# A change to a kernel

A Trainium2 kernel in raw Bass. Each change is traced through the code before it is run; then its result is given, and at the end why.

## The inputs

From the reference program:

~~~python
D_MODEL = 1024
BATCH = 1
SEQ = 256
DEPTH = 2
DEC_BATCH = 1
DEC_SEQ = 64
PAST_LEN = 512
CHUNK = 64
N_A_LAYERS = DEPTH // 2
N_B_LAYERS = DEPTH - N_A_LAYERS
N_DENSE = (DEPTH + 1) // 2
N_MOE = DEPTH // 2
GDN_HEADS = 8
GDN_DK = 128
GDN_DV = 128
GDN_QK_W = GDN_HEADS * GDN_DK
GDN_V_W = GDN_HEADS * GDN_DV
GDN_CONV_DIM = 2 * GDN_QK_W + GDN_V_W
GDN_IN_W = GDN_CONV_DIM + GDN_V_W + 2 * GDN_HEADS
CONV_W = 4
FOX_HEADS = 16
FOX_HEAD_DIM = D_MODEL // FOX_HEADS
FOX_W = FOX_HEADS * FOX_HEAD_DIM
KV_PROJ_W = 2 * FOX_W + FOX_HEADS
Q_BLOCK = 128
D_FF = 2816
N_EXPERTS = 8
TOP_K = 2
D_FF_EXPERT = 2816
NORM_EPS = 1e-6
kernel_name = "yoco_gdn_fox_stream_step"
~~~

The reference program's inputs, by name, type and shape:

~~~text
x_prompt: float32 [1, 256, 1024]
x_sample: float32 [1, 64, 1024]
c_prompt: float32 [1, 1024]
c_sample: float32 [1, 1024]
cache_k: float32 [1, 512, 16, 64]
cache_v: float32 [1, 512, 16, 64]
cache_logf: float32 [1, 512, 16]
state_delta: float32 [1, 1, 8, 128, 128]
state_conv: float32 [1, 1, 3, 3072]
ada_w: float32 [2, 1024, 6144]
ada_b: float32 [2, 6144]
pre_mix_g: float32 [2, 1024]
post_mix_g: float32 [2, 1024]
pre_ffn_g: float32 [2, 1024]
post_ffn_g: float32 [2, 1024]
gdn_w_in: float32 [1, 1024, 4112]
gdn_conv_w: float32 [1, 4, 3072]
gdn_a_log: float32 [1, 8]
gdn_dt_bias: float32 [1, 8]
gdn_o_gain: float32 [1, 128]
gdn_w_out: float32 [1, 1024, 1024]
kv_norm_g: float32 [1024]
kv_ada_w: float32 [1024, 2048]
kv_ada_b: float32 [2048]
kv_w: float32 [1024, 2064]
kv_b_f: float32 [16]
fox_w_q: float32 [1, 1024, 1024]
fox_w_o: float32 [1, 1024, 1024]
ffn_w_gate: float32 [1, 1024, 2816]
ffn_w_up: float32 [1, 1024, 2816]
ffn_w_down: float32 [1, 2816, 1024]
moe_router_w: float32 [1, 1024, 8]
moe_router_b: float32 [1, 8]
moe_w_gate: float32 [1, 8, 1024, 2816]
moe_w_up: float32 [1, 8, 1024, 2816]
moe_w_down: float32 [1, 8, 2816, 1024]
~~~

## The kernel

This version passes the check below. Parts that the changes do not touch are left out, as marked.

~~~python
import numpy as np
import concourse.bass as bass
import concourse.mybir as mybir
from concourse.alu_op_type import AluOpType as ALU
from contextlib import ExitStack
F32 = mybir.dt.float32
F32R = mybir.dt.float32r
I32 = mybir.dt.int32
U32 = mybir.dt.uint32
ACT = mybir.ActivationFunctionType
AX = mybir.AxisListType
P = 128
D = 1024
KT = D // P
TP, TS = 256, 64
T = TP + TS
STREAMS = ((0, TP), (TP, TS))
TOKEN_TILES = ((0, 128), (128, 128), (256, 64))
PAST = 512
H, DK = 8, 128
GC = 2 * H + H // 2
QKV_T = 3 * H
GDN_IN = 4 * D + 2 * H
CONV = 4
FH, FD = 16, 64
FF = 2816
FT = FF // P
NE = 8
EPS = 1e-6
SLAB = 2048
RAW = 6
SPL = 3
# ... lines 33 to 35 left out
LOG_EXP = "natural_log_exp_and_others"
C_AT = 6
N_ADA = 6 * KT
# ... lines 39 to 44 stand in the diff
    def take(self, count):
        before = self.n
        self.n += count
        return before
class Serial:
    def __init__(self, sem):
        self.sem, self.n = sem, 0
    def on(self, eng):
        def run(ins):
            ins.then_inc(self.sem, 1)
            self.n += 1
            eng.wait_ge(self.sem, self.n)
# ... lines 57 to 59 left out
def hbm_outputs(nc):
    out, order = {}, []
# ... lines 62 to 85 left out
        _, name, k0, kts, c0, n = UP[j]
# ... lines 87 to 90 left out
def slab_list(i):
    slabs, first = [], {}
# ... lines 93 to 113 left out
    for e in range(NE):
        for j in range(EXPERT_SLABS):
            slabs.append(moe_parts(i, e, j))
    return slabs, first
def ada_slabs(i):
    def wide(w, c0, c1):
        w = w.rearrange("(k p) n -> p k n", p=P)
# ... lines 121 to 131 stand in the diff
    return order
class Kernel:
    def __init__(self, nc, ctx, i, o):
        self.nc, self.ctx, self.i, self.o = nc, ctx, i, o
        self.slabs, self.first = slab_list(i)
# ... lines 137 to 141 left out
        self.place = {item: p for p, item in enumerate(self.ring)}
        sb = self.sb
        self.raw = sb("raw", [P, RAW, SLAB])
        self.x_flat, self.y_flat = sb("xT", [P, 3 * D]), sb("yT", [P, 3 * D])
        self.xT, self.yT = (t[:, 0:KT * T].rearrange("p (k n) -> p k n", k=KT) for t in (self.x_flat, self.y_flat))
# ... lines 147 to 152 left out
        self.mod = sb("mod", [P, 2 * N_ADA + 2 * KT, 2])
        self.vec_b = sb("vec_b", [P, 89])
        self.coef = sb("coef", [P, KT, 2])
# ... lines 156 to 159 left out
        self.ps = [ctx.enter_context(nc.psum_tensor(f"bank{b}", [P, 512], F32)) for b in range(8)]
        self.raw_full = [self.sem(f"raw_full{s}") for s in range(RAW)]
# ... lines 162 to 164 left out
        self.ada_full = [self.sem(f"ada_full{s}") for s in range(2 * SPL)]
        self.ada_read = self.sem("ada_read")
        self.ada_copied, self.ada_turned, self.ada_kept = self.sem("ada_copied"), self.sem("ada_turned"), self.sem("ada_kept")
        self.dve_chain = Serial(self.sem("dve_chain"))
        self.act_chain = Serial(self.sem("act_chain"))
# ... lines 170 to 175 stand in the diff
        self.ada_sum = self.x_flat[:, KT * T + T + 120:KT * T + T + 128]
        self.mask = self.y_flat[:, KT * T:KT * T + 2 * P]
        self.stores = [self.sem("stores")]
# ... lines 179 to 182 left out
    def sb(self, name, shape, dt=F32):
        return self.ctx.enter_context(self.nc.sbuf_tensor(name, shape, dt))
    def sem(self, name):
        return self.ctx.enter_context(self.nc.semaphore(name))
# ... lines 187 to 196 left out
    def slot(self, n):
        return self.at(n) % RAW
# ... lines 199 to 201 left out
    def load_next(self, sp):
# ... lines 203 to 210 left out
        else:
            for words, cols, kts, src in self.slabs[n]:
                width = sum(part[1] for part in self.slabs[n])
                sp.dma_start(self.slab_view(self.raw, p % RAW, words, cols, kts, width), src).then_inc(full, 16)
        self.loaded += 1
    def load_through(self, sp, p):
        while self.loaded <= min(p, len(self.ring) - 1):
            self.load_next(sp)
# ... lines 219 to 228 left out
    def split_hi(self, act, n):
        words = self.used(n)
        act.wait_ge(self.raw_full[self.slot(n)], self.full_count(n))
        if n >= SPL:
            act.wait_ge(self.split_read, n - SPL + 1)
        act.activation(self.halves_of(n)[0][:, 0:words], self.raw[:, self.slot(n), 0:words], ACT.Copy).then_inc(self.hi_ready, 1)
    def split_lo(self, dve, n):
        words = self.used(n)
        dve.wait_ge(self.raw_full[self.slot(n)], self.full_count(n))
        dve.wait_ge(self.hi_ready, n + 1)
        w_hi, w_lo = self.halves_of(n)
        dve.tensor_tensor(w_lo[:, 0:words], self.raw[:, self.slot(n), 0:words], w_hi[:, 0:words], ALU.subtract).then_inc(self.raw_split, 1)
# ... lines 241 to 248 left out
    def ada_load(self, sp, n):
        if n >= 2 * SPL:
            sp.wait_ge(self.ada_read, n - 2 * SPL + 1)
        sp.dma_start(self.ada_ring[n % (2 * SPL)], self.ada_src[n]).then_inc(self.ada_full[n % (2 * SPL)], 16)
    def ada_tile(self, n):
        if ("ada", n) in self.place:
            return self.raw[:, self.place["ada", n] % RAW, :].rearrange("p (k n) -> p k n", n=512)
        return self.ada_ring[n % (2 * SPL)]
    def ada_arrived(self, pe, n):
        if ("ada", n) in self.place:
# ... lines 259 to 265 stand in the diff
        self.ada_first = groups[0]
        self.ada_total = len(groups) * (ADA_GROUP + 1)
        self.ada_done = {"pe": 0, "act": 0, "dve": 0}
    def ada_unit(self, eng, count):
        for _ in range(min(count, self.ada_total - self.ada_done[eng])):
            g, j = divmod(self.ada_done[eng], ADA_GROUP + 1)
# ... lines 272 to 276 left out
    def ada_pe(self, pe, count=1):
        for g, j, n in self.ada_unit("pe", count):
            if j < ADA_GROUP:
                self.ada_arrived(pe, n)
                if j == 0 and g:
                    pe.wait_ge(self.ada_kept, g)
                block, half = divmod(j, 2)
                for q in range(KT // 2):
                    last = pe.matmul(self.ada_banks(g)[0][32 * q:32 * q + 32, :],
                                     self.c_pad[:, half * (KT // 2) + q, C_AT - 2 * block:C_AT - 2 * block + 32],
                                     self.ada_tile(n)[:, q, :], start=(j == 0), stop=(j == ADA_GROUP - 1))
                last.then_inc(self.ada_read, 1)
            else:
                pe.wait_ge(self.ada_copied, g + 1)
                for q in range(4):
                    last = pe.matmul(self.ada_banks(g)[1][:, 8 * q:8 * q + 8], self.ada_rows[:, q * P:(q + 1) * P], self.ada_sum[:],
                                     start=True, stop=True)
                last.then_inc(self.ada_turned, 1)
    def ada_act(self, act, count=1):
        for g, j, n in self.ada_unit("act", count):
            if j == ADA_GROUP:
                act.wait_ge(self.ada_read, n)
                act.activation(self.ada_rows[:], self.ada_banks(g)[0][:], ACT.Copy).then_inc(self.ada_copied, 1)
    def ada_dve(self, dve, count=1):
        for g, j, n in self.ada_unit("dve", count):
            if j == ADA_GROUP:
                dve.wait_ge(self.ada_turned, g + 1)
                tiles = slice(16 * ADA_ORDER[g], 16 * ADA_ORDER[g] + 16)
                mod = self.mod[:, tiles, :].rearrange("p (j q) s -> p q j s", q=4)
# ... lines 306 to 311 stand in the diff
        return pe.matmul(out, w_lo, x_hi, start=False, stop=stop)
    def store(self, eng, q, dst, src):
        eng.dma_start(dst, src).then_inc(self.stores[q], 16)
        self.n_store[q] += 16
    def x_normed(self, kt, s):
        return self.ps[1 + kt // 2][:, kt % 2 * TP:kt % 2 * TP + TP] if s == 0 else self.ps[5][:, kt * TS:(kt + 1) * TS]
    def gain(self, name, layer=0):
        c = self.GAINS[name] + KT * layer
        return self.vec_b[:, c:c + KT]
# ... lines 321 to 323 left out
SH_M, SC_M, GT_M, SH_F, SC_F, GT_F = range(6)
KV_MOD = N_ADA
def setup_phase(k):
    nc, i = k.nc, k.i
    x_tok = k.y_tok
# ... lines 329 to 335 stand in the diff
            nc.semaphore("small_in") as small_in, nc.semaphore("const_ready") as const_ready, \
            nc.semaphore("turned") as turned, nc.semaphore("copied") as copied, \
            nc.semaphore("c_cleared") as cleared, nc.semaphore("c_ready") as cond_ready, nc.Block() as block:
        conds, first, loads, late = [], [], [], []
        k.late = late
        def rows(dst, src):
            loads.append((dst, src))
# ... lines 343 to 353 left out
        for n, name in enumerate(("pre_mix_g", "post_mix_g", "pre_ffn_g", "post_ffn_g")):
            cond(rows_b[16 * n:16 * n + 16], i[name].rearrange("l (r c) -> (l r) c", c=P))
        cond(rows_b[64:72], i["kv_norm_g"].rearrange("(r c) -> r c", c=P))
        cond(rows_b[72:73], i["gdn_o_gain"])
# ... lines 358 to 365 stand in the diff
        other(k.b_router[:], i["moe_router_b"][0].partition_broadcast(P))
        other(k.b_forget[:], i["kv_b_f"].partition_broadcast(P))
        for dst, name in ((k.a_log, "gdn_a_log"), (k.dt_bias, "gdn_dt_bias")):
            for c in range(2):
# ... lines 370 to 390 stand in the diff
            pool.memset(k.ones[:], 1.0)
            pool.memset(k.eps[:], EPS)
            pool.memset(k.ident[:], 0.0)
# ... lines 394 to 401 left out
            for n in range(6):
                size = 1 << n
                m = masks[:, n, :].rearrange("p (j r) -> p j r", r=2 * size)
                blocks, first, low = P // (2 * size), (size, 0)[n == 0], (1, -1)[n == 0]
# ... lines 406 to 408 left out
                run(pool.affine_select(out=m, in_=m, compare_op=ALU.is_ge, fill=0.0, base=first + size - 1,
                                       pattern=[[2 * size, blocks], [0, 2 * size]], channel_multiplier=-1))
                last = pool.affine_select(out=m, in_=m, compare_op=ALU.is_ge, fill=0.0, base=(size - 1, -size)[n == 0],
                                          pattern=[[0, blocks], [-low, 2 * size]], channel_multiplier=0)
            last.then_inc(const_ready, 1)
# ... lines 414 to 420 stand in the diff
                    last = pe.transpose(k.ps[6 + n % 2][:, q * width:(q + 1) * width], src, k.ident[0:src.shape[0], 0:src.shape[0]])
                last.then_inc(turned, 1)
            pe.wait_ge(const_ready, 1)
# ... lines 424 to 444 stand in the diff
            for dst, src in conds:
                act.dma_start(dst, src).then_inc(rows_in, 16)
            for dst, src in first:
                act.dma_start(dst, src).then_inc(first_in, 16)
            for dst, src in loads:
                act.dma_start(dst, src).then_inc(small_in, 16)
            act.wait_ge(copied, 1)
# ... lines 452 to 457 left out
            for t, (t0, nt) in enumerate(TOKEN_TILES):
                last = act.activation(row_squares[0:nt, :], x_tok[0:nt, t, :], ACT.Square, accum_out=ss[0:nt, t:t + 1])
                if t < 2:
                    run(last)
# ... lines 462 to 471 stand in the diff
            dve.memset(k.c_pad[:], 0.0).then_inc(cleared, 1)
            dve.wait_ge(const_ready, 1)
            run = k.dve_chain.on(dve)
            for rs in (slice(0, TS), slice(TS, P)):
                last = dve.tensor_copy(k.tri_half[rs, :], k.tri_incl[rs, rs])
            run(last)
# ... lines 478 to 503 stand in the diff
        self.residual, self.rstd = residual, k.rstd
        self.k_coef = k.coef_next if residual else k.coef
        take = {n: s.take for n, s in k.sig.items()}
# ... lines 507 to 515 left out
    def ready(self, pe, kt):
        pe.wait_ge(self.k.sig["lo"].sem, self.lo0 + kt + 1)
    def high_ready(self, pe, kt):
        pe.wait_ge(self.k.sig["hi"].sem, self.hi0 + kt + 1)
    def scaled(self, pe, kt):
        sig = self.k.sig
# ... lines 522 to 527 left out
    def scale_act(self, act, kt):
        k, sig = self.k, self.k.sig
        act.wait_ge(sig["times"].sem, self.timed(kt))
        for s, (c0, n) in enumerate(STREAMS):
            last = act.activation(k.yT[:, kt, c0:c0 + n], k.yT[:, kt, c0:c0 + n], ACT.Identity,
                                  scale=self.k_coef[:, kt, s:s + 1], bias=self.shift[:, kt, s:s + 1])
        last.then_inc(sig["by_act"].sem, 1)
    def scale_dve(self, dve, kt):
        k, sig = self.k, self.k.sig
# ... lines 537 to 549 left out
    def coefs(self, dve):
        k = self.k
        k.dve_chain.on(dve)(dve.tensor_scalar(self.k_coef[:], self.scale, 1.0, None, ALU.add))
        dve.tensor_tensor(self.k_coef[:], self.k_coef[:], self.gain.unsqueeze(2).to_broadcast([P, KT, 2]), ALU.mult).then_inc(k.sig["coef"].sem, 1)
    def early_act(self, act):
        act.wait_ge(self.k.sig["coef"].sem, self.coef0 + 1)
        for kt in range(self.n_act):
# ... lines 557 to 561 left out
        dve.wait_ge(self.k.sig["coef"].sem, self.coef0 + 1)
        for kt in range(self.n_act, KT):
            self.scale_dve(dve, kt)
    def act(self, act):
        k, sig = self.k, self.k.sig
        act.wait_ge(sig["coef"].sem, self.coef0 + 1)
# ... lines 568 to 577 left out
        for kt in range(1, KT):
# ... lines 579 to 583 left out
    def dve(self, dve):
        k, sig = self.k, self.k.sig
        run = k.dve_chain.on(dve)
        def low(kt):
            if self.hi is not None:
                dve.wait_ge(sig["hi"].sem, self.hi0 + kt + 1)
                dve.tensor_tensor(self.lo[:, kt, :], k.yT[:, kt, :], self.hi[:, kt, :], ALU.subtract).then_inc(sig["lo"].sem, 1)
# ... lines 591 to 602 left out
        dve.wait_ge(sig["coef"].sem, self.coef0 + 1)
        for kt in range(self.n_act, KT):
            self.scale_dve(dve, kt)
        for kt in range(4, KT):
# ... lines 607 to 620 left out
        self.k, self.src, self.hi, self.lo = k, src, hi, lo
        self.hi0, self.lo0 = k.sig["hi"].take(KT), k.sig["lo"].take(KT)
# ... lines 623 to 627 left out
        for kt in range(KT):
            act.activation(self.hi[:, kt, :], self.src[:, kt, :], ACT.Copy).then_inc(self.k.sig["hi"].sem, 1)
    def dve(self, dve):
        for kt in range(KT):
            dve.wait_ge(self.k.sig["hi"].sem, self.hi0 + kt + 1)
            dve.tensor_tensor(self.lo[:, kt, :], self.src[:, kt, :], self.hi[:, kt, :], ALU.subtract).then_inc(self.k.sig["lo"].sem, 1)
def mixed_phase(k, n0, n_slabs, n_k, x_hi, x_lo, gate, gain, sums, renewal, row_out=None, modulation=False):
    nc, sig = k.nc, k.sig
# ... lines 636 to 638 left out
    take = {n: sig[n].take for n in sig}
# ... lines 640 to 646 left out
    with nc.Block() as block:
# ... lines 648 to 656 left out
                sp.wait_ge(sig["copied"].sem, copied0 + QKV_T // 4)
# ... lines 658 to 666 left out
        def _(pe):
# ... lines 668 to 681 left out
            def aside(s, step):
# ... lines 683 to 685 left out
            dense_tiles(k, pe, n0, n_slabs, n_k, x_hi, x_lo, k.ps[0:6], bank_free, half_done=sig["part"].sem, aside=aside)
# ... lines 687 to 689 left out
            pe.matmul(sum_bank, k.ones[:], k.squares[:, (KT - 1) % 2, :], start=False, stop=True).then_inc(sig["part"].sem, 1)
# ... lines 691 to 694 left out
            pe.matmul(grown_bank, k.ones[:], grown_sum, start=True, stop=True).then_inc(sig["part"].sem, 1)
            modulate(2)
        @block.scalar
        def _(act):
            def stats(t):
                bank = k.ps[t % 6]
                if t == KT - 2:
                    act.wait_ge(sig["part"].sem, part0 + 1)
# ... lines 703 to 722 left out
            act.wait_ge(sig["coef"].sem, coef0 + 1)
# ... lines 724 to 731 left out
            act.wait_ge(sig["part"].sem, part0 + 2)
# ... lines 733 to 759 left out
            dve.tensor_tensor(k.coef[:], gate, gain.unsqueeze(2).to_broadcast([P, KT, 2]), ALU.mult).then_inc(sig["coef"].sem, 1)
# ... lines 761 to 769 left out
                        dve.tensor_copy(row_out[rows, q // 4, :], k.ps[6 + q // 4][rows, :]).then_inc(sig["copied"].sem, 1)
# ... lines 771 to 778 left out
            dve.wait_ge(sig["part"].sem, part0 + 3)
# ... lines 780 to 810 left out
        for half, q in steps:
# ... lines 812 to 826 left out
def conv_phase(k, h32, h_hi, h_lo, qkv, z_silu, last_rows, lnb, g):
    nc, n0, n_slabs = k.nc, k.first["w_in"], 16
    scale, shift = k.mod_tiles(0, SC_M), k.mod_tiles(0, SH_M)
    hi_done, lo_done = k.sig["hi"].sem, k.sig["lo"].sem
    hi0, lo0 = k.sig["hi"].take(KT), k.sig["lo"].take(KT)
    scaled, scaled0 = k.sig["scaled"].sem, k.sig["scaled"].take(KT)
    with nc.sbuf_tensor("xp", [P, 4, T + 6], F32) as xp, nc.sbuf_tensor("conv_acc", [P, 2, T + 3], F32) as acc, \
            nc.semaphore("z_ready") as z_ready, \
            nc.semaphore("xp_ready") as xp_ready, nc.semaphore("xp_ctx") as xp_ctx, nc.semaphore("conv_done") as conv_done, \
            nc.semaphore("conv_step") as conv_step, nc.semaphore("silu_done") as silu_done, \
            nc.semaphore("rows_kept") as rows_kept, nc.sbuf_tensor("gate_a", [P, 2, GC], F32) as ta, \
            nc.semaphore("ba_done") as ba_done, nc.semaphore("a_ready") as a_ready, nc.semaphore("exp_ready") as exp_ready, \
# ... lines 839 to 843 left out
        def _(sp):
            for n in range(n0 + 3, n0 + n_slabs):
                if n == n0 + RAW + 1:
                    for dst, src in k.late:
                        sp.dma_start(dst, src).then_inc(k.late_in, 16)
                k.load_through(sp, k.at(n))
        @block.tensor
        def _(pe):
            def bank_free(tile):
                if tile - 6 >= QKV_T:
                    pe.wait_ge(z_ready, tile - 5 - QKV_T)
                elif tile >= 6:
                    pe.wait_ge(xp_ready, tile - 5)
            def gate_products(s, step):
                if not GATES_AT <= s < GATES_AT + 2:
                    return
                n = 2 * KT * (s - GATES_AT) + step
                group, kt = divmod(n, KT)
                if n == 0:
                    pe.wait_ge(k.late_in, 16 * len(k.late))
                if group < 2:
                    c = group
                    last = pe.matmul(psum[:, :, H * c:H * c + H], h32[:, kt, P * c:P * c + P], wba[:, kt, :, :], start=(kt == 0),
                                     stop=(kt == KT - 1))
                else:
                    part = group - 2
                    rows, hs = slice(TS * part, TS * part + TS), slice(4 * part, 4 * part + 4)
# ... lines 871 to 878 stand in the diff
        def _(act):
            def silu(t):
                act.wait_ge(conv_done, t + 1)
                act.activation(qkv[:, t, 0:TP], acc[:, t % 2, 0:TP], ACT.Silu)
                act.activation(qkv[:, t, TP:T], acc[:, t % 2, TP + 3:T + 3], ACT.Silu).then_inc(silu_done, 1)
            def finish(s):
                act.wait_ge(k.split_read, n0 + s + 1)
                for t in (2 * s, 2 * s + 1):
                    bank = k.ps[t % 6]
                    if t < QKV_T:
# ... lines 889 to 891 left out
                        act.activation(xp[:, t % 4, 3:3 + TP], bank[:, 0:TP], ACT.Copy)
                        act.activation(xp[:, t % 4, TP + 6:T + 6], bank[:, TP:T], ACT.Copy).then_inc(xp_ready, 1)
                    else:
                        act.activation(z_silu[:, t - QKV_T, :], bank[:, 0:T], ACT.Silu).then_inc(z_ready, 1)
# ... lines 896 to 901 stand in the diff
            for s in range(n_slabs):
                if s >= 1:
                    finish(s - 1)
# ... lines 905 to 909 left out
                if s == GATES_AT + 3:
# ... lines 911 to 916 left out
                    act.activation(ta[:].rearrange("p a j -> p (a j)"), ta[:].rearrange("p a j -> p (a j)"), ACT.Ln, bias=1.0).then_inc(exp_ready, 1)
            finish(n_slabs - 1)
        @block.vector
        def _(dve):
            def conv(t):
# ... lines 922 to 925 left out
                w, x, a = k.conv_cols[:, t, :], xp[:, t % 4, :], acc[:, t % 2, :]
                dve.tensor_scalar(a, x[:, 0:T + 3], w[:, 0:1], None, ALU.mult).then_inc(conv_step, 1)
                for tap in range(1, CONV):
                    dve.wait_ge(conv_step, 3 * t + tap)
# ... lines 930 to 946 stand in the diff
                if s >= 1:
                    for t in (2 * s - 2, 2 * s - 1):
                        if t < QKV_T:
# ... lines 950 to 961 left out
        def _(pool):
            for t in range(QKV_T):
# ... lines 964 to 966 left out
                pool.tensor_copy(xp[:, t % 4, TP + 3:TP + 6], k.conv_cols[:, t, 4:7]).then_inc(xp_ctx, 1)
# ... lines 968 to 970 left out
def unit_phase(k, qkv):
    nc, pieces = k.nc, 2 * H * T // 512
    flat = qkv[:, 0:2 * H, :].rearrange("p t n -> p (t n)")
    sig = k.sig
# ... lines 975 to 978 left out
    with nc.sbuf_tensor("unit_sq", [P, 4, 512], F32) as sq, nc.sbuf_tensor("unit_inv", [P, pieces, 512], F32) as inv, \
# ... lines 980 to 985 left out
        def _(act):
            act.preload_act_table_set(LOG_EXP)
            for j in range(pieces):
                act.wait_ge(summed, summed0 + j + 1)
                act.activation(inv[:, j, :], k.ps[1 + j % 4][:], ACT.Ln, bias=k.eps[:]).then_inc(logs, 1)
            for j in range(pieces):
                act.wait_ge(logs, logs0 + j + 1)
                act.activation(inv[:, j, :], inv[:, j, :], ACT.Exp, scale=-0.5).then_inc(root, 1)
            k.ada_act(act, 5)
        @block.tensor
        def _(pe):
            for j in range(pieces):
# ... lines 998 to 1000 left out
                pe.matmul(k.ps[1 + j % 4][:], k.ones[:], sq[:, j % 4, :], start=True, stop=True).then_inc(summed, 1)
            k.ada_pe(pe, 5)
        @block.vector
        def _(dve):
# ... lines 1005 to 1013 left out
            k.ada_dve(dve, 5)
LEVELS = 5
def delta_phase(k, qkv, lnb, g, oT, z_silu, hi, lo, last_rows):
    nc, i, o = k.nc, k.i, k.o
# ... lines 1018 to 1023 stand in the diff
            return mem.enter_context(nc.sbuf_tensor(name, shape, F32))
        def sem(name):
            return mem.enter_context(nc.semaphore(name))
# ... lines 1027 to 1050 left out
        sig = k.sig
# ... lines 1052 to 1057 left out
        hi_done, hi_done0 = sig["hi"].sem, sig["hi"].take(5)
        lo_done, lo_done0 = sig["lo"].sem, sig["lo"].take(5)
        n_out = k.first["w_out"]
        block = mem.enter_context(nc.Block())
        b = k.ps
        U = (0, 1, 2)
        S = 2
# ... lines 1065 to 1090 left out
        def by64(bank, nh=H):
# ... lines 1092 to 1121 left out
        def _(pe):
            def rows(u):
                pe.wait_ge(ug_ready, u + 1)
                if u:
                    pe.wait_ge(v_ready, u)
                if u < S:
                    for half in range(2):
                        last = pe.matmul(b[1 + half][:], k.ones[:], ug[:, 512 * half:512 * half + 512], start=True, stop=True)
                else:
                    for part, rs in enumerate(both):
                        pe.matmul(b[2][rs, 0:256], k.ones[rs, 0:HALF], ug[rs, 256 * part:256 * part + 256], start=True, stop=False)
                    pe.matmul(b[2][:, 0:256], k.ident[:], k.neg_mask[:].unsqueeze(1).to_broadcast([P, 4, HALF]), start=False, stop=True)
                    last = pe.matmul(b[1][:], k.ones[:], ug[:, 0:512], start=True, stop=True)
                last.then_inc(rows_done, 1)
# ... lines 1136 to 1155 left out
            def turn(u, src, banks):
                for h in range(H):
                    if u < S:
                        last = pe.transpose(by128(banks[h // 4])[:, h % 4, :], src[:, h, :], k.ident[:])
                    else:
                        rs, j = part_of(h)
                        last = pe.matmul(by128(banks[0])[rs, j, :], src[:, h, :], k.ident[:], start=True, stop=True)
                return last
# ... lines 1164 to 1180 left out
            def product(j):
# ... lines 1182 to 1189 left out
                bank = by64(p_bank(j))
# ... lines 1191 to 1210 left out
            def off(c):
                pe.wait_ge(xy_ready, item(LEVELS, c) + 1)
                bank = by64((b[7], b[2])[c])
# ... lines 1214 to 1216 left out
            def join(c):
                pe.wait_ge(join_ready, c + 1)
                pe.wait_ge(w_ready, len(steps))
                bank = by64((b[1], b[7])[c])
# ... lines 1221 to 1311 left out
            for half in range(2):
                for h in range(4 * half, 4 * half + 4):
                    bank = by128((b[1], b[7])[half])
# ... lines 1315 to 1326 left out
        def _(dve):
# ... lines 1328 to 1451 left out
            def low(n):
                dve.wait_ge(hi_done, hi_done0 + n + 1)
                dve.tensor_tensor(piece(lo, n), piece(oT, n), piece(hi, n), ALU.subtract).then_inc(lo_done, 1)
# ... lines 1455 to 1602 left out
def copy_phase(k, n0, n_slabs, n_k, x_hi, x_lo, dst, scale=1.0, renewal=None, rows=None, caches=None, modulation=False):
# ... lines 1604 to 1707 left out
            def low(f):
                dve.wait_ge(hi_ready, f + 1)
                dve.tensor_tensor(a_lo[:, f, :], a32[f % 2], a_hi[:, f, :], ALU.subtract).then_inc(lo_ready, 1)
# ... lines 1711 to 1730 left out
        turned, turned0 = k.sig["turned"].sem, k.sig["turned"].take(8)
        copied, copied0 = k.sig["copied"].sem, k.sig["copied"].take(8)
# ... lines 1733 to 1749 left out
            def rows(out, tiles, j):
                n = tiles[j][1]
                for q in range(j + 1):
                    src, nk = tiles[q]
                    rhs = k.tri_incl[0:nk, 0:n] if q == j else k.ones[0:nk, 0:n]
                    last = pe.matmul(out, src, rhs, start=(q == 0), stop=(q == j))
                return last
# ... lines 1757 to 1766 left out
            def turn(n):
                if n == 0:
                    pe.wait_ge(caches_in, 32)
                elif n == 1:
                    pe.wait_ge(pre, 1)
                elif n == 4:
                    pe.wait_ge(sums_kept, 1)
                if n % 4 >= 2:
                    pe.wait_ge(copied, copied0 + n - 1)
                t, half = divmod(n, 2)
                for q in range(4):
                    last = pe.transpose(turn_bank(n)[:, q * P:(q + 1) * P], past_k[:, t, (4 * half + q) * P:(4 * half + q + 1) * P],
                                        k.ident[:])
                last.then_inc(turned, 1)
# ... lines 1781 to 1865 left out
        self.first, self.rest = first, rest
# ... lines 1867 to 1872 left out
        for part, rs in enumerate((slice(0, FD), slice(FD, P))):
# ... lines 1874 to 1883 left out
        self.turned, self.copied = k.sig["turned"].sem, k.sig["copied"].sem
        self.turned0, self.copied0 = k.sig["turned"].take(6), k.sig["copied"].take(6)
    def pe(self, pe, n):
        t, half = divmod(n, 2)
        t0, nt = TOKEN_TILES[t]
# ... lines 1889 to 1894 left out
        t, half = divmod(n, 2)
        nt = TOKEN_TILES[t][1]
# ... lines 1897 to 1930 left out
        turned, turned_copied, mixed = sem("p_turned"), sem("p_copied"), sem("mixed")
# ... lines 1932 to 1934 left out
        block = mem.enter_context(nc.Block())
        b = k.ps
        own, past = (b[1], b[2]), b[3]
        rows = (slice(0, FD), slice(FD, P))
# ... lines 1939 to 1976 left out
            def turn(p):
                pe.wait_ge(normed, p + 1)
                s = sc[:, p % 3, :]
                for part in range(2):
                    for j in range(3):
                        pe.transpose(b[4 + part][:, j * P:(j + 1) * P], s[:, (3 * part + j) * P:(3 * part + j + 1) * P], k.ident[:])
                for j in range(PAST // P):
                    pe.transpose(b[6][:, j * P:(j + 1) * P], s[:, C_PAST + j * P:C_PAST + (j + 1) * P], k.ident[:])
                pe.transpose(b[5][0:TS, 3 * P:4 * P], s[:, C_NEW:C_PAST], k.ident[:]).then_inc(turned, 1)
# ... lines 1986 to 2030 left out
                def take(out, scores, bias, so_far, lowest):
                    return dve.tensor_tensor_reduce(out, scores, bias, -1.0, so_far, ALU.add, ALU.min, lowest)
# ... lines 2033 to 2050 left out
            def low(p):
                dve.wait_ge(high_copied, p + 1)
                dve.tensor_tensor(o_lo[:, p, :], out_bank(p)[:, 0:T], o_hi[:, p, :], ALU.subtract).then_inc(out_copied, 1)
# ... lines 2054 to 2119 left out
        run, mask = self.k.pool_chain.on(pool), self.mask
        run(pool.memset(self.v_new[TS:P, 2, :], 0.0))
        run(pool.memset(mask[:], 0.0))
        run(pool.affine_select(out=mask[:, P:2 * P], in_=mask[:, P:2 * P], compare_op=ALU.is_ge, fill=MASKED, base=0,
                               pattern=[[-1, P]], channel_multiplier=1))
# ... lines 2125 to 2129 left out
def moe_phase(k, mem, renewal, h32, h_tok, row, w, idx_f, idx, rounds, slots, scattered_in, y_in, final, gates_ready):
# ... lines 2131 to 2143 left out
    with ExitStack() as sems:
        def sem(name):
            return sems.enter_context(nc.semaphore(name))
        silu_done, a_done, turned, a_hi_done, a_lo_done = (sem(n) for n in ("e_silu_done", "e_act_done", "e_turned", "e_hi", "e_lo"))
# ... lines 2148 to 2153 left out
        picked, one, two, place = (sb(n, [P, 3, NE]) for n in ("picked", "one", "two", "place"))
# ... lines 2155 to 2160 left out
        side_turned, side_turned0 = k.sig["part"].sem, k.sig["part"].take(1)
# ... lines 2162 to 2166 left out
        block = sems.enter_context(nc.Block())
# ... lines 2168 to 2278 left out
        def _(pe):
# ... lines 2280 to 2297 left out
            def turn_rows(src, n):
                t, half = divmod(n, 2)
                t0, nt = TOKEN_TILES[t]
# ... lines 2301 to 2344 left out
            def turn(r, e, c):
                pe.wait_ge(a_done, silus(r, e, c) + 1)
                if e or c >= 2:
                    pe.wait_ge(a_lo_done, silus(r, e, c) - 1)
                for q in range(CHUNKS[c][1] // P):
                    last = pe.transpose(TB[c % 2][:, q * P:(q + 1) * P], a32[:, c % 2, q * P:(q + 1) * P], k.ident[:])
                last.then_inc(turned, 1)
            def run_round(r):
# ... lines 2353 to 2360 left out
                for e in range(NE):
# ... lines 2362 to 2364 left out
                    for j in range(UP_SLABS):
                        c, name, k0, kts, _, n = UP[j]
                        bank = G[name == "moe_w_up"]
# ... lines 2368 to 2398 left out
                for t, (t0, nt) in enumerate(TOKEN_TILES):
                    for n in range(2):
                        c = slice(512 * n, 512 * n + 512)
                        bank = (G, TB, Y)[t][n][0:nt, :]
# ... lines 2403 to 2410 left out
        def _(act):
# ... lines 2412 to 2466 left out
            def scale(r, t, by):
# ... lines 2468 to 2504 left out
        def _(dve):
# ... lines 2506 to 2592 left out
            def low(r, e, c):
                n = CHUNKS[c][1]
                q = slice(4 * c, 4 * c + n // P)
                dve.wait_ge(a_hi_done, silus(r, e, c) + 1)
                dve.tensor_tensor(a_lo[:, q, :], TB[c % 2][:, 0:n].rearrange("p (q n) -> p q n", n=P), a_hi[:, q, :],
                                  ALU.subtract).then_inc(a_lo_done, 1)
# ... lines 2599 to 2658 left out
        self.rows = k.raw[:, 2:4, :].rearrange("p a n -> p (a n)")[:, 0:3 * D].rearrange("p (t n) -> p t n", t=3)
    def act(self, act):
        k, sums, root = self.k, self.sums, self.k.sig["root"].sem
        run = k.act_chain.on(act)
# ... lines 2663 to 2670 left out
        nt = TOKEN_TILES[2][1]
# ... lines 2672 to 2679 left out
        k, sums, rows = self.k, self.sums, self.rows
# ... lines 2681 to 2701 left out
        nt = TOKEN_TILES[2][1]
# ... lines 2703 to 2710 left out
        for t, (t0, nt) in enumerate(TOKEN_TILES):
# ... lines 2712 to 2714 left out
def build(nc, i, o):
    ctx = ExitStack()
    with ctx:
# ... lines 2718 to 2720 left out
        k.c_pad = ctx.enter_context(nc.sbuf_tensor("c_pad", [P, KT, 32 + C_AT], F32))
        k.ada_rows = k.squares[:].rearrange("p a n -> p (a n)")[:, 0:512]
# ... lines 2723 to 2726 left out
        k.masks = early.enter_context(nc.sbuf_tensor("masks", [P, 6, TS], F32))
        k.tri_half = early.enter_context(nc.sbuf_tensor("tri_half", [P, TS], F32))
        k.neg_mask = early.enter_context(nc.sbuf_tensor("neg_mask", [P, TS], F32))
        k.conv_cols = early.enter_context(nc.sbuf_tensor("conv_cols", [P, QKV_T, 7], F32))
        split = ctx.enter_context(ExitStack())
# ... lines 2732 to 2738 stand in the diff
            return tuple(stack.enter_context(nc.sbuf_tensor(f"{name}_{part}", [P, tiles, T], F32R)) for part in ("hi", "lo"))
        with ExitStack() as gdn:
            def sb(name, shape, dt=F32):
                return gdn.enter_context(nc.sbuf_tensor(name, shape, dt))
            with nc.sbuf_tensor("z_silu", [P, H, T], F32) as z_silu:
# ... lines 2744 to 2746 left out
            with nc.sbuf_tensor("qkv", [P, QKV_T, T], F32) as qkv:
# ... lines 2748 to 2751 left out
            with nc.sbuf_tensor("lnb", [P, GC], F32) as lnb, nc.sbuf_tensor("g", [P, GC], F32) as g:
                with ExitStack() as s:
                    h32 = k.yT
                    h_hi, h_lo = parts(s, "h_mix0")
# ... lines 2756 to 2769 left out
            mixed_phase(k, k.first["w_out"], 4, [KT], o_hi, o_lo, k.mod_tiles(0, GT_M), k.gain("post_mix", 0),
                        sb("mix_sums", [P, 6, T]), to_ffn, row_out, modulation=True)
        early.close()
        with ExitStack() as s:
            a_hi, a_lo = parts(s, "ffn_act", FT)
            with ExitStack() as s2:
                h_hi, h_lo = parts(s2, "h_ffn0")
# ... lines 2777 to 2779 left out
            mixed_phase(k, k.first["ffn_down"], 12, [8, 8, 6], a_hi, a_lo, k.mod_tiles(0, GT_F), k.gain("post_ffn", 0),
                        s.enter_context(nc.sbuf_tensor("ffn_sums", [P, 6, T], F32)), to_kv, modulation=True)
        slots = nc.dram_tensor("slot_rows_far", (NE * SLOTS, D), F32).ap()
        with ExitStack() as s:
            def sb(name, shape, dt=F32):
                return s.enter_context(nc.sbuf_tensor(name, shape, dt))
            h_hi, h_lo = parts(s, "h_one")
# ... lines 2787 to 2798 left out
                        Renewal(k, k.gain("pre_mix", 1), k.mod_tiles(1, SC_M), k.mod_tiles(1, SH_M), False, False))
# ... lines 2800 to 2826 left out
def kernel(**inputs):
# ... lines 2828 to 2832 left out
    got = run_bass_kernel_spmd(nc, [{f"in_{name}": a for name, a in arrays.items()}], core_ids=[0]).results[0]
    order = [("y", 0), ("y", 1)] + [(name, s) for s in range(2) for name in ("k", "v", "logf", "delta", "conv")]
    return tuple(got[f"out_{name}{s}"] for name, s in order)
~~~

## The check

Each version is built for the chip and then run in the instruction-level simulator with its race detector on. The run must end, and the outputs must be finite and agree with the reference within bounds. A version can fail by a data race, a semaphore race, a deadlock, NaN or inf, wrong values, a read of memory that it has not written, or a refusal by the build. The simulator fills memory that was never written with NaN and refuses most reads of bytes that still belong to an earlier tile.

## Change 1, to the kernel above

~~~diff
--- before.py
+++ after.py
@@ -39,6 +39,7 @@
 ADA_GROUP = 8
 ADA_ORDER = (0, 1, 2, 5, 6, 3, 4)
 ADA_EARLY = 5
+FIRST_BLOCKS = (0, 2, 1, 3)
 class Signal:
     def __init__(self, sem):
         self.sem, self.n = sem, 0
@@ -121,11 +122,13 @@
         return [w[:, k0:k0 + KT // 2, c:c + 512] for c in range(c0, c1, 512) for k0 in (0, KT // 2)]
     ada = i["ada_w"]
     every = wide(ada[0], 0, 6 * D) + wide(i["kv_ada_w"], 0, 2 * D) + wide(ada[1], 0, 6 * D)
-    return [every[ADA_GROUP * g + j] for g in ADA_ORDER for j in range(ADA_GROUP)]
+    return [every[ADA_GROUP * g + (2 * FIRST_BLOCKS[j // 2] + j % 2 if g == 0 else j)] for g in ADA_ORDER for j in range(ADA_GROUP)]
 def ring_order(first, n_slabs):
     before = {first["ffn_up"] + AHEAD: ADA_EARLY, first["kv_w"] + AHEAD: ADA_EARLY + 1}
     order = []
     for n in range(n_slabs):
+        if n == first["w_in"] + 1:
+            order += [("ada", j) for j in range(ADA_GROUP // 2, ADA_GROUP)]
         if n in before:
             order += [("ada", ADA_GROUP * before[n] + j) for j in range(ADA_GROUP)]
         order.append(("w", n))
@@ -170,6 +173,8 @@
         self.pool_chain = Serial(self.sem("pool_chain"))
         self.sig = {n: Signal(self.sem(f"mix_{n}")) for n in ("scaled", "added", "squared", "summed", "part", "logs", "root", "coef",
                                                               "times", "by_act", "by_dve", "hi", "lo", "crossed", "grown", "old", "turned", "copied")}
+        self.half_copied, self.half_turned = self.sig["copied"].sem, self.sig["turned"].sem
+        self.sig["copied"].take(1), self.sig["turned"].take(1)
         self.rstd = self.x_flat[:, KT * T:KT * T + T]
         self.coef_next = sb("coef_next", [P, KT, 2])
         self.vec_a = self.x_flat[:, KT * T + T + 8:KT * T + T + 120]
@@ -259,7 +264,7 @@
             p = self.place["ada", n]
             pe.wait_ge(self.raw_full[p % RAW], self.full_at(p))
         else:
-            pe.wait_ge(self.ada_full[n % (2 * SPL)], 16 * (n // (2 * SPL) + 1))
+            pe.wait_ge(self.ada_full[n % (2 * SPL)], 16 * sum(("ada", m) not in self.place for m in range(n % (2 * SPL), n + 1, 2 * SPL)))
     def ada_banks(self, g):
         return (self.ps[0], self.ps[0]) if g < ADA_EARLY else (self.ps[4], self.ps[7])
     def ada_units(self, groups):
@@ -306,6 +311,31 @@
                 bias = self.vec_a[:, tiles].rearrange("p (j q) -> p q j", q=4).unsqueeze(3).to_broadcast([P, 4, 4, 2])
                 got = self.ada_banks(g)[1][:, 0:32].rearrange("p (q j s) -> p q j s", q=4, j=4)
                 dve.tensor_tensor(mod, got, bias, ALU.add).then_inc(self.ada_kept, 1)
+    def first_pe(self, pe, n):
+        part, j = divmod(n, ADA_GROUP // 2)
+        block, half = FIRST_BLOCKS[n // 2], n % 2
+        bank = (self.ps[0], self.ps[7])[part]
+        self.ada_arrived(pe, n)
+        for q in range(KT // 2):
+            last = pe.matmul(bank[32 * q:32 * q + 32, :], self.c_pad[:, half * (KT // 2) + q, C_AT - 2 * block:C_AT - 2 * block + 32],
+                             self.ada_tile(n)[:, q, :], start=(j == 0), stop=(j == ADA_GROUP // 2 - 1))
+        last.then_inc(self.ada_read, 1)
+    def first_turn(self, pe, part):
+        pe.wait_ge((self.half_copied, self.ada_copied)[part], 1)
+        bank = (self.ps[0], self.ps[6])[part]
+        for q in range(4):
+            last = pe.matmul(bank[:, 8 * q:8 * q + 8], self.ada_rows[:, q * P:(q + 1) * P], self.ada_sum[:], start=True, stop=True)
+        last.then_inc((self.half_turned, self.ada_turned)[part], 1)
+    def first_act(self, act, part):
+        act.wait_ge(self.ada_read, (part + 1) * ADA_GROUP // 2)
+        act.activation(self.ada_rows[:], (self.ps[0], self.ps[7])[part][:], ACT.Copy).then_inc((self.half_copied, self.ada_copied)[part], 1)
+    def first_dve(self, dve, part):
+        dve.wait_ge((self.half_turned, self.ada_turned)[part], 1)
+        bank, blocks = (self.ps[0], self.ps[6])[part], slice(part, 4, 2)
+        mod = self.mod[:, 0:16, :].rearrange("p (j q) s -> p q j s", q=4)[:, :, blocks, :]
+        bias = self.vec_a[:, 0:16].rearrange("p (j q) -> p q j", q=4)[:, :, blocks].unsqueeze(3).to_broadcast([P, 4, 2, 2])
+        got = bank[:, 0:32].rearrange("p (q j s) -> p q j s", q=4, j=4)[:, :, blocks, :]
+        return dve.tensor_tensor(mod, got, bias, ALU.add)
     def three(self, pe, out, w_hi, w_lo, x_hi, x_lo, start, stop):
         pe.matmul(out, w_hi, x_hi, start=start, stop=False)
         pe.matmul(out, w_hi, x_lo, start=False, stop=False)
@@ -329,7 +359,7 @@
     with nc.sbuf_tensor("row_squares", [P, D], F32) as row_squares, \
             nc.sbuf_tensor("rows_a", [112, P], F32) as rows_a, \
             nc.sbuf_tensor("rows_b", [89, P], F32) as rows_b, \
-            nc.sbuf_tensor("conv_rows", [7, QKV_T * P], F32) as conv_rows, \
+            nc.sbuf_tensor("conv_rows", [4 * QKV_T, 2, P], F32) as conv_rows, \
             nc.sbuf_tensor("block_masks", [P, 6, P], F32) as masks, \
             nc.sbuf_tensor("x_squares", [P, 3], F32) as ss, nc.sbuf_tensor("x_diag", [P, 3, P], F32) as diag, \
             nc.semaphore("rows_in") as rows_in, nc.semaphore("first_in") as first_in, nc.semaphore("x_root") as root, nc.semaphore("x_diag_ready") as diag_ready, \
@@ -358,8 +388,8 @@
         rows(rows_a[0:48], i["ada_b"][0].rearrange("(r c) -> r c", c=P))
         rows(rows_a[48:64], i["kv_ada_b"].rearrange("(r c) -> r c", c=P))
         rows(rows_a[64:112], i["ada_b"][1].rearrange("(r c) -> r c", c=P))
-        rows(conv_rows[0:4], i["gdn_conv_w"][0])
-        rows(conv_rows[4:7], i["state_conv"][0, 0])
+        rows(conv_rows[:, 0, :], i["gdn_conv_w"][0].rearrange("t (q c) -> (t q) c", c=P))
+        rows(conv_rows[0:3 * QKV_T, 1, :], i["state_conv"][0, 0].rearrange("t (q c) -> (t q) c", c=P))
         other(k.wba[:], i["gdn_w_in"][0].rearrange("(k p) n -> p k n", p=P)[:, :, 4 * D:GDN_IN])
         other(k.wlf[:], i["kv_w"].rearrange("(k p) n -> p k n", p=P)[:, :, 2 * D:2 * D + FH])
         other(k.w_router[:], i["moe_router_w"][0].rearrange("(k p) n -> p k n", p=P))
@@ -370,21 +400,20 @@
                 other(dst[:, H * c:H * c + H], i[name][0].partition_broadcast(P))
             for part in range(2):
                 other(dst[TS * part:TS * part + TS, 2 * H:GC], i[name][0, 4 * part:4 * part + 4].partition_broadcast(TS))
-        turns = [([rows_b[:]], 89, k.vec_b[:].unsqueeze(1))]
+        turns = [([rows_b[:]], 89, k.vec_b[:].unsqueeze(1), 89)]
         for t, (t0, nt) in enumerate(TOKEN_TILES):
             for half in range(2):
                 ins = [x_tok[0:nt, t, (4 * half + q) * P:(4 * half + q + 1) * P] for q in range(4)]
-                turns.append((ins, nt, k.xT[:, 4 * half:4 * half + 4, t0:t0 + nt]))
-        turns.append(([rows_a[:]], 112, k.vec_a[:].unsqueeze(1)))
-        turns.append(([conv_rows[:, q * P:(q + 1) * P] for q in range(QKV_T)], 7, k.conv_cols[:]))
+                turns.append((ins, nt, k.xT[:, 4 * half:4 * half + 4, t0:t0 + nt], nt))
+        turns.append(([rows_a[:]], 112, k.vec_a[:].unsqueeze(1), 112))
+        turns.append(([conv_rows[:, 0, :]], 4 * QKV_T, k.conv_cols[:, :, 0:4].rearrange("p q t -> p t q"), QKV_T))
+        turns.append(([conv_rows[0:3 * QKV_T, 1, :]], 3 * QKV_T, k.conv_cols[:, :, 4:7].rearrange("p q t -> p t q"), QKV_T))
         n_first = 7
         @block.sync
         def _(sp):
-            for n in range(ADA_GROUP - 1):
+            for n in range(ADA_GROUP // 2):
                 k.ada_load(sp, n)
-            k.load_through(sp, 0)
-            k.ada_load(sp, ADA_GROUP - 1)
-            k.load_through(sp, 2)
+            k.load_through(sp, ADA_GROUP // 2)
         @block.gpsimd
         def _(pool):
             run = k.pool_chain.on(pool)
@@ -414,7 +443,7 @@
         @block.tensor
         def _(pe):
             def turn(n):
-                ins, width, _ = turns[n]
+                ins, width, _, _ = turns[n]
                 if n >= 2:
                     pe.wait_ge(copied, n - 1)
                 for q, src in enumerate(ins):
@@ -424,21 +453,22 @@
             pe.wait_ge(rows_in, 16 * len(conds))
             turn(0)
             pe.wait_ge(cond_ready, 1)
-            k.ada_pe(pe, 2)
+            for n in range(2):
+                k.first_pe(pe, n)
             pe.wait_ge(first_in, 16 * len(first))
             for n in range(1, n_first):
                 turn(n)
-            k.ada_pe(pe, 2)
+            for n in range(2, 4):
+                k.first_pe(pe, n)
+            pe.wait_ge(small_in, 16 * len(loads))
+            for n in range(n_first, len(turns)):
+                turn(n)
             pe.wait_ge(diag_ready, 1)
+            k.first_turn(pe, 0)
             for t, (t0, nt) in enumerate(TOKEN_TILES):
                 for kt in range(KT):
                     out = k.x_normed(kt, t // 2)[:, t0 % TP:t0 % TP + nt]
                     pe.matmul(out, x_tok[0:nt, t, kt * P:(kt + 1) * P], diag[0:nt, t, 0:nt], start=True, stop=True)
-            pe.wait_ge(small_in, 16 * len(loads))
-            for n in range(n_first, len(turns)):
-                turn(n)
-            k.ada_pe(pe, 4)
-            k.ada_pe(pe, 1)
         @block.scalar
         def _(act):
             run = k.act_chain.on(act)
@@ -462,10 +492,8 @@
             run(last)
             run(act.activation(ss[:], ss[:], ACT.Ln, scale=1.0 / D, bias=k.eps[:]))
             act.activation(ss[:], ss[:], ACT.Exp, scale=-0.5).then_inc(root, 1)
+            k.first_act(act, 0)
             k.ahead_hi(act, 0)
-            k.ada_act(act, 4)
-            k.ada_act(act, 4)
-            k.ada_act(act, 1)
         @block.vector
         def _(dve):
             dve.memset(ss[:], 1.0)
@@ -478,26 +506,24 @@
             dve.tensor_scalar(k.neg_mask[:], k.tri_half[:], 1.0, -MASKED, ALU.subtract, ALU.mult)
             dve.tensor_reduce(k.ada_sum[:], k.ident[:].rearrange("p (j c) -> p c j", c=32)[:, 0:8, :], AX.X, ALU.add)
             def copy(n):
-                ins, width, dst = turns[n]
+                ins, width, dst, inner = turns[n]
                 dve.wait_ge(turned, n + 1)
-                src = k.ps[6 + n % 2][:, 0:len(ins) * width].rearrange("p (q n) -> p q n", n=width)
+                src = k.ps[6 + n % 2][:, 0:len(ins) * width].rearrange("p (q n) -> p q n", n=inner)
                 dve.tensor_copy(dst, src).then_inc(copied, 1)
             for n in range(n_first):
                 copy(n)
-            k.ada_dve(dve, 4)
             dve.wait_ge(root, 1)
             for t in range(3):
                 last = dve.tensor_scalar(diag[:, t, :], k.ident[:], ss[:, t:t + 1], None, ALU.mult)
             last.then_inc(diag_ready, 1)
             for n in range(n_first, len(turns)):
                 copy(n)
+            dve.wait_ge(copied, len(turns))
+            run(k.first_dve(dve, 0))
             dve.wait_ge(const_ready, 2)
             for rs in (slice(0, TS), slice(TS, P)):
                 dve.tensor_tensor(k.masks[rs, :, :], masks[rs, :, rs], k.ident[rs, rs].unsqueeze(1).to_broadcast([TS, 6, TS]), ALU.add)
-            dve.wait_ge(copied, len(turns))
             k.ahead_lo(dve, 0)
-            k.ada_dve(dve, 4)
-            k.ada_dve(dve, 1)
 class Renewal:
     def __init__(self, k, gain, scale, shift, halves=True, residual=True):
         self.k, self.gain, self.scale, self.shift, self.hi, self.lo = k, gain, scale, shift, None, None
@@ -871,8 +897,14 @@
                     last = pe.matmul(psum[rows, :, 2 * H:GC], h32[:, kt, TP:T], wba[:, kt, :, hs], start=(kt == 0), stop=(kt == KT - 1))
                 if n == 4 * KT - 1:
                     last.then_inc(ba_done, 1)
+            def beside(s, step):
+                if s == 0 and KT <= step < KT + ADA_GROUP // 2:
+                    k.first_pe(pe, ADA_GROUP // 2 + step - KT)
+                    if step == KT + ADA_GROUP // 2 - 1:
+                        k.first_turn(pe, 1)
+                gate_products(s, step)
             dense_tiles(k, pe, n0, n_slabs, [KT], h_hi, h_lo, k.ps[0:6], bank_free,
-                        (lambda kt: pe.wait_ge(hi_done, hi0 + kt + 1) if kt else pe.wait_ge(lo_done, lo0 + 1), lambda kt: pe.wait_ge(lo_done, lo0 + kt + 1)), aside=gate_products)
+                        (lambda kt: pe.wait_ge(hi_done, hi0 + kt + 1) if kt else pe.wait_ge(lo_done, lo0 + 1), lambda kt: pe.wait_ge(lo_done, lo0 + kt + 1)), aside=beside)
         def read_before(s):
             return (n0) + s
         @block.scalar
@@ -896,6 +928,8 @@
             for kt in range(KT):
                 act.wait_ge(scaled, scaled0 + kt + 1)
                 act.activation(h_hi[:, kt, :], h32[:, kt, :], ACT.Copy).then_inc(hi_done, 1)
+                if kt == KT // 2 - 1:
+                    k.first_act(act, 1)
                 if kt == KT - 2:
                     k.ahead_hi(act, n0 + 1)
             k.ahead_hi(act, n0 + AHEAD - 1)
@@ -930,17 +964,28 @@
                     ins = dve.scalar_tensor_tensor(a, x[:, tap:tap + T + 3], w[:, tap:tap + 1], a, ALU.mult, ALU.add)
                     ins.then_inc(conv_step if tap < CONV - 1 else conv_done, 1)
             run = k.dve_chain.on(dve)
-            run(dve.tensor_scalar(k.coef[:], scale, 1.0, None, ALU.add))
-            run(dve.tensor_tensor(k.coef[:], k.coef[:], k.gain("pre_mix").unsqueeze(2).to_broadcast([P, KT, 2]), ALU.mult))
+            def coefs(part):
+                tiles = slice(4 * part, 4 * part + 4)
+                run(dve.tensor_scalar(k.coef[:, tiles, :], scale[:, tiles, :], 1.0, None, ALU.add))
+                run(dve.tensor_tensor(k.coef[:, tiles, :], k.coef[:, tiles, :],
+                                      k.gain("pre_mix")[:, tiles].unsqueeze(2).to_broadcast([P, KT // 2, 2]), ALU.mult))
+            def low(kt):
+                dve.wait_ge(hi_done, hi0 + kt + 1)
+                dve.tensor_tensor(h_lo[:, kt, :], h32[:, kt, :], h_hi[:, kt, :], ALU.subtract).then_inc(lo_done, 1)
+            coefs(0)
             for kt in range(KT + 1):
+                if kt == KT // 2:
+                    low(kt - 1)
+                    k.first_dve(dve, 1).then_inc(k.ada_kept, 1)
+                    dve.wait_ge(k.ada_kept, 1)
+                    coefs(1)
                 if kt < KT:
                     for s, (c0, n) in enumerate(STREAMS):
                         last = dve.tensor_scalar(h32[:, kt, c0:c0 + n], k.x_normed(kt, s), k.coef[:, kt, s:s + 1],
                                                  shift[:, kt, s:s + 1], ALU.mult, ALU.add)
                     last.then_inc(scaled, 1)
-                if kt:
-                    dve.wait_ge(hi_done, hi0 + kt)
-                    dve.tensor_tensor(h_lo[:, kt - 1, :], h32[:, kt - 1, :], h_hi[:, kt - 1, :], ALU.subtract).then_inc(lo_done, 1)
+                if kt and kt != KT // 2:
+                    low(kt - 1)
             k.ahead_lo(dve, n0 + AHEAD - 1)
             for s in range(n_slabs):
                 k.ahead_lo(dve, n0 + s + AHEAD)
@@ -1018,6 +1063,7 @@
     HALF = P // 2
     scratch = k.raw[:].rearrange("p a n -> p (a n)")
     def words(a, n):
+        a = (a + SLAB * (k.slot(k.first["w_out"]) - k.first["w_out"])) % (RAW * SLAB)
         return scratch[:, a:a + n]
     with ExitStack() as mem:
         def sb(name, shape):
@@ -2732,7 +2778,6 @@
         k.split_buffers(split, "in")
         right = ctx.enter_context(ExitStack())
         k.ada_buffers(right, "start")
-        k.ada_units([0])
         setup_phase(k)
         right.close()
         def parts(stack, name, tiles=KT):
~~~

### Trace

1. Hunks in order, no judgement.
- `FIRST_BLOCKS = (0, 2, 1, 3)`; `ada_slabs` permutes the eight tiles of group 0.
- `ring_order` inserts ada tiles 4..7 after the first `w_in` slab; every later ring position moves by 4.
- One unit of `mix_copied` and one of `mix_turned` are taken as `half_copied` and `half_turned`.
- `ada_arrived` counts only tiles outside the ring.
- New `first_pe`, `first_turn`, `first_act`, `first_dve`: banks 0 and 0 for part 0, banks 7 and 6 for part 1.
- `conv_rows` becomes `[96, 2, P]`; two DMAs and two turns replace 24 small transposes.
- Setup: SP loads 4 ada tiles plus ring positions 0..4; the PE, ACT and DVE orders change.
- Conv phase: `beside`, `first_act(act, 1)`, split `coefs`, moved `low`.
- Delta phase: `words` rotates its offset. `build` drops `ada_units([0])`.

2. Tile order. `every[2*b + half]` is column block b, K half. Part 0 (n=0..3) is blocks 0,0,2,2; part 1 is 1,1,3,3. `first_pe` takes `block = FIRST_BLOCKS[n // 2]`, `half = n % 2`, which agrees. Block b covers mod tiles 4b..4b+3, so part 0 gives shift tiles 0..3 and scale tiles 0..3 (mod 8..11). `slice(part, 4, 2)` picks blocks {0,2} or {1,3}. Block 2 uses `c_pad` columns 2..33 with the condition at 6,7, so it lands in rows 4,5, the (j=2, s) columns after the turn. Values agree.

3. Accumulation flags. Each part has `start=(j == 0)` and stop at j=3, in each of four 32-partition quadrants. The setup turns between n=1 and n=2 write banks 6 and 7 only, so the written-bits of bank 0 survive. `first_turn` uses start=True on disjoint columns with nothing to accumulate, and the Trainium skill (PSUM) says `first_mm` clears bits and not data. Closed.

4. Conv rows. `"t (q c) -> (t q) c"` gives 4*24=96 rows and 3*24=72 rows. The transposes are [96,128] with ident 96 and [72,128] with ident 72. The copy views 96 columns as [P,4,24] and 72 as [P,3,24]; the destinations `conv_cols[:, :, 0:4]` and `[:, :, 4:7]` rearranged to `p t q` have the same shapes. The other turns keep inner = width. Rows 72..95 of the second plane are never written, nor read. Closed; the buffer shrinks from 12288 to 1024 bytes per partition.

5. Setup waits. There are 10 turns, 0..9. PE turn 9 needs `copied` >= 8, so DVE copy 7, which follows `wait_ge(root, 1)`. ACT reaches root after `copied` >= 1 without any wait on later PE work. ACT `first_act(0)` needs `ada_read` >= 4, supplied by PE before turn 7. PE `first_turn(0)` then has `half_copied`. DVE `first_dve(0)` follows `copied` = 10, so `vec_a` from turn 7 has landed. No cycle.

6. Setup banks. ACT reads bank 0 after `ada_read` 4; PE writes it again only after `half_copied`; DVE reads it after `half_turned`. The x_normed products use banks 1..5, and turns use 6 and 7 with a wait on the copy two back. No collision. The PE stream now ends on x_normed matmuls without an increment, and conv DVE reads them. Are they ordered? Only the end of `nc.Block()` stands between; its body is not printed. The Block boundary is a join of the engines elsewhere too: `conv_cols`, for example, is written by DVE in setup and read by GpSimd in the conv phase without a wait on `copied`. That suggests a join but does not itself prove a drain of the last matmul, so a small doubt remains.

7. Conv phase cycle. DVE at kt=4 needs `ada_turned` 1, from `first_turn(pe, 1)` at step KT+3 = 11 of slab 0. Does PE need h_hi[4] before that? If step were the plain ordinal of 16 (tile, kt) pairs, eight steps would exhaust kt 0..3 of both tiles and step 9 would hang. The loop header printed is `for half, q in steps:` with no enumeration, which suits a step of half*KT+q; the body is left out. With that number, steps 8..11 are tile 1, q=0..3.

8. Under that numbering a kt-outer walk visits (0,0),(1,0),...,(0,3),(1,3), and all of 8..11 fall before q=4. Is kt-outer order supported? The wait for kt=0 is on `lo_done` 1, which follows the scaling of kt=1, exactly the two x_normed tiles in bank 1 that tile 1 overwrites. This early guard fits tile 1 starting right after (0,0). A tile-outer walk would hang at q=4. The deciding body is left out, so this closes by inference.

9. The rest of that chain: PE at (1,3) needs lo 4. DVE issues `low(3)` before `first_dve(1)`, and it needs `hi_done` 4. ACT issues hi 3 before `first_act(1)`, which waits `ada_read` 8. PE delivers 8, ACT copies, PE turns into bank 6, DVE adds, increments `ada_kept`, waits 1, then `coefs(1)`. The removed and moved `low` calls still make 8: kt 0..2, 3 before coefs, 4..7. `low(3)` is skipped the second time by `kt != KT // 2`. No cycle.

10. Conv PSUM and `ada_rows`. Bank 7 is read by ACT before `ada_copied`; bank 6 by DVE before `scaled` 5. The gate products sit at `GATES_AT`, whose value is not printed; if later than slab 0 they follow all kt waits. `ada_rows` was last read in setup by `first_turn(0)`, completed before `half_turned`, which DVE waited for, so the ACT rewrite is behind it.

11. Ring. Positions: w0=0, ada4..7=1..4, w1=5, w2=6, w3=7. `load_through(sp, 4)` fits six slots. The first conv trip loads 5, then 6 into slot 0 (w0 already split in setup), then 7 into slot 1, which must await the read of ada4, supplied in slab 0. ACT needs only w1 and w2 (5 and 6) before slab 0 ends if AHEAD is 2. No dependence on position 7 comes early. PE's wait uses `full_at(p)`, the existing path for ring tiles.

12. Counters. For n=8 the sum is over m=2,8: 32. For n=10, m=4 is in the ring, so 16. Right, since ada4 no longer loads that buffer. After group 0: `ada_read` 8, and `ada_copied`, `ada_turned`, `ada_kept` 1 each, what group 1 expects from `wait_ge(self.ada_kept, g)`. The `take(1)` calls match one increment each on `mix_copied` and `mix_turned`.

13. Scratch. If `w_out` starts at slab 16, its slot goes from 16%6=4 to 20%6=2. The shift is 2-16=-14, 4 modulo 6, so an old slot 4 offset becomes slot 2. A region crossing old offset 4096 would run over the end; those calls are left out. The fixed `k.raw[:, 2:4, :]` of the final class is not rotated; whether the last slabs are all split by then is in left-out lines.

14. Weighing. No printed line yields a certain fault. The riskiest new access is PE's part 1 inside slab 0, closed by `low(kt - 1)` before `first_dve(dve, 1)` and by step numbers 8..11 meaning tile 1, q 0..3. If that reading were wrong, a hang would come first; next come a race on unrotated raw slots and one at the setup block's end. The forecast is a pass.

Verdict before the run: it passes the check (chance of passing: 77 in 100).

### Result

The version passed the check. It also gave the right result on a Trainium2 chip.

## Why change 1 passed

A near version failed with a data race:

~~~text
RaceCondition: Single-core race (core 0)
WRITE(xp) without proper synchronization with prior op WRITE(ada_start) that updates ada_full4 to 16, but this WRITE only waited on ada_full4 >= 0. The prior op is SDMA packets on HWDGE queue of SP (qSPDynamicHW) engines 0,1,2,3,4,5,6,7,8,9,10,11,12,13,14,15 (#5 on engine 0).
Prior Instruction I-57 :  SP DMACopy out=[dt.float32@ada_start_set+8192:[[12288, 128], [512, 4], [1, 512]]] in=[dt.float32@in_ada_w_set+512:[[6144, 128], [786432, 4], [1, 512]]] queue=qSPDynamicHW mode=Copy oob_is_err=True cce_op=AluOpType.bypass single_packet=False ant_dge_precooked=True  update:S[ada_full4]+=16
[cut]
~~~

From that version to this one:

~~~diff
--- before.py
+++ after.py
@@ -128,4 +128,6 @@
     order = []
     for n in range(n_slabs):
+        if n == first["w_in"] + 1:
+            order += [("ada", j) for j in range(ADA_GROUP // 2, ADA_GROUP)]
         if n in before:
             order += [("ada", ADA_GROUP * before[n] + j) for j in range(ADA_GROUP)]
@@ -263,5 +265,5 @@
             pe.wait_ge(self.raw_full[p % RAW], self.full_at(p))
         else:
-            pe.wait_ge(self.ada_full[n % (2 * SPL)], 16 * (n // (2 * SPL) + 1))
+            pe.wait_ge(self.ada_full[n % (2 * SPL)], 16 * sum(("ada", m) not in self.place for m in range(n % (2 * SPL), n + 1, 2 * SPL)))
     def ada_banks(self, g):
         return (self.ps[0], self.ps[0]) if g < ADA_EARLY else (self.ps[4], self.ps[7])
@@ -412,8 +414,5 @@
             for n in range(ADA_GROUP // 2):
                 k.ada_load(sp, n)
-            k.load_through(sp, 0)
-            for n in range(ADA_GROUP // 2, ADA_GROUP):
-                k.ada_load(sp, n)
-            k.load_through(sp, 2)
+            k.load_through(sp, ADA_GROUP // 2)
         @block.gpsimd
         def _(pool):
@@ -1065,4 +1064,5 @@
     scratch = k.raw[:].rearrange("p a n -> p (a n)")
     def words(a, n):
+        a = (a + SLAB * (k.slot(k.first["w_out"]) - k.first["w_out"])) % (RAW * SLAB)
         return scratch[:, a:a + n]
     with ExitStack() as mem:
~~~

The riskiest point is the lifetime of the late half of group 0. Tiles 4 to 7 are now first read in the conv phase by `k.first_pe(pe, ADA_GROUP // 2 + step - KT)`, but the "start" ada buffers are freed by `right.close()` straight after `setup_phase(k)`. The line `order += [("ada", j) for j in range(ADA_GROUP // 2, ADA_GROUP)]` puts those tiles in `raw`, which is allocated for the whole kernel. Setup then issues `ada_load` for tiles 0 to 3 only, and `first_pe` waits for all four before setup ends.

The near version kept `for n in range(ADA_GROUP // 2, ADA_GROUP): k.ada_load(sp, n)`. Its message names I-57, a write to `ada_start+8192`, which is 4 × 2048 elements, so buffer 4. The source offset 512 is column block 1, which is tile 4. No setup engine waits for `ada_full4`, so the later write to `xp` over those bytes is unordered with the DMA. The Trainium skill (DMA) says only the full completion count shows that the data has landed; the lifetime rule comes from the code and the message.

Two hunks follow from the move: `ada_arrived` no longer counts ring tiles, and `words` rotates with `w_out`'s ring slot. The chip run gave the right result.

The trace in hindsight. The forecast was right, but no step asks why tiles 4 to 7 left `ada_start`: the lifetime risk was never tested. Step 11 places them in ring positions 1 to 4, which is the real protection, without saying so.

Step 7 is false in one number: "step 9 would hang". With eight zero-based steps 0 to 7 for kt 0 to 3, step 8 is already kt 4 and would hang.

Steps 7 and 8 guess the left-out lines that set slab 0's walk and step numbers; steps 10, 11 and 13 rest on left-out lines (`GATES_AT`, the ring's waits, the `words` calls, the last use of `raw`). The result settles as harmless the doubts on the Block's end, the step numbering, the scratch rotation and the fixed `k.raw[:, 2:4, :]`.

To carry over. When a change moves the consumer of a prefetched tile into a later phase, check that the tile's buffer outlives that phase and that every DMA into a buffer that is freed is waited for before its bytes are reused. If the tile moves to a shared ring, recount the semaphore targets and the slot-based offsets too.
